# Two-layer recurrent trunk with linear-recurrence and state-space mixers and feed-forward blocks

A Trainium2 kernel in Tile, and a series of changes to it. Each change is traced through the code, then its result is given.

The kernel keeps 576 token columns in eight [128, 576] residual tiles `x` and passes them through an even mixer, an odd state-space mixer, feed-forward blocks and gated per-layer embeddings. Each product with a streamed weight is formed from high and low float32r parts in three TensorE passes that accumulate in PSUM; ScalarE and VectorE make the parts and empty the banks, and GpSimd takes some SBUF work. The odd mixer handles sixteen units in four groups: `feed` convolves two units ahead, `gate` prepares the next gate, `prelude` builds a group's shared tiles, `scan` computes a unit, and `group_out` adds a finished group into `x`. These weights are streamed by DMA through two "raw" slots. Dependencies between tiles and the limited slots of each tag order the engines, and a slot is reused only after every access to its earlier tile.

## The inputs

The reference program's inputs, by name, type and shape:

~~~text
x_prompt: float32 [1, 512, 1024]
x_sample: float32 [8, 8, 1024]
state_hgrn: float32 [1, 8, 4, 128, 128]
state_lru_h: float32 [1, 8, 512]
state_lru_conv: float32 [1, 8, 3, 512]
state_ssm: float32 [1, 8, 32, 64, 128]
state_ssm_conv: float32 [1, 8, 3, 3072]
p_prompt: float32 [2, 1, 512, 256]
p_sample: float32 [2, 8, 8, 256]
g_mix: float32 [2, 1024]
g_ffn: float32 [2, 1024]
g_ple: float32 [2, 1024]
g_final: float32 [1024]
w_even_in: float32 [1, 1024, 3072]
hgrn_lb: float32 [1, 512]
hgrn_gnorm: float32 [1, 512]
lru_conv_w: float32 [1, 4, 512]
lru_conv_b: float32 [1, 512]
lru_wa: float32 [1, 4, 128, 128]
lru_ba: float32 [1, 4, 128]
lru_wx: float32 [1, 4, 128, 128]
lru_bx: float32 [1, 4, 128]
lru_lam: float32 [1, 512]
w_even_out: float32 [1, 1024, 1024]
ssm_in: float32 [1, 1024, 5152]
ssm_conv_w: float32 [1, 4, 3072]
ssm_conv_b: float32 [1, 3072]
ssm_dt_bias: float32 [1, 32]
ssm_a_log: float32 [1, 32]
ssm_d: float32 [1, 32]
ssm_gnorm: float32 [1, 2048]
ssm_out: float32 [1, 2048, 1024]
ffn_w1: float32 [2, 1024, 2816]
ffn_w3: float32 [2, 1024, 2816]
ffn_w2: float32 [2, 2816, 1024]
ple_up: float32 [2, 256, 1024]
ple_gate: float32 [2, 1024, 1024]
~~~

## The kernel

This version passes the check below. Parts that the changes do not touch are left out, as marked.

~~~python
import math
from contextlib import ExitStack
import numpy as np
import concourse.bacc as _bacc
import concourse.bass as bass
import concourse.tile as tile
from concourse import mybir
from concourse._compat import with_exitstack
from concourse.bass_utils import run_bass_kernel_spmd
F = mybir.dt.float32
R = mybir.dt.float32r
I32 = mybir.dt.int32
U8 = mybir.dt.uint8
AF = mybir.ActivationFunctionType
OP = mybir.AluOpType
P = 128
D = 1024
KD = D // P
SEQ = 512
NB = 8
LB = 8
T = SEQ + NB * LB
HF = T // 2
NCH = SEQ // P
EPS = 1e-6
DFF = 2816
NF = DFF // P
CW = 4
LRU_C = 8.0
NH = 4
TP = (CW - 1) + SEQ + NB * (CW - 1 + LB)
TC = TP - (CW - 1)
SB0 = SEQ + CW - 1
SBW = CW - 1 + LB
NG = 4
RAW, WPRE = 2, 3
UPB, UB, YB, EB, ECB, LOOK = 1, 7, 12, 1, 1, 2
OUT_AT = {4: [(0, range(0, 4))], 5: [(0, range(4, 8))], 8: [(1, range(0, 4))], 9: [(1, range(4, 8))],
          12: [(2, range(0, 3))], 13: [(2, range(3, 5))], 14: [(2, range(5, 7))], 15: [(2, range(7, 8)), (3, range(8))]}
GT = [[4 * g, 4 * g + 1, 4 * g + 2, 4 * g + 3, 16 + g, 20 + g] for g in range(NG)]
LEVELS = (64, 32, 16, 8, 4, 2, 1)
def param_table():
    names = [("g_mix", 2 * KD), ("g_ffn", 2 * KD), ("g_ple", 2 * KD), ("g_final", KD), ("lb", 4), ("gnorm", 4),
             ("lcw", 16), ("lcb", 4), ("lba", 4), ("lbx", 4), ("lam", 4), ("scw", 96), ("scb", 24), ("sgn", 16),
             ("sd", 16), ("dtb", 1), ("alog", 1), ("lh0", 4 * NB)]
    off, at = {}, 0
    for n, w in names:
        off[n] = at
        at += w
    return off, at
PAR, NPAR = param_table()
def const_table():
    names = [("ident", P), ("ones", P), ("smask", T), ("tri", P), ("tri8", 64), ("blk", NB), ("vblk", NB), ("sel", 32), ("psel", 64)]
    off, at = {}, 0
    for n, w in names:
        off[n] = at
        at += w
    return off, at
CST, NCST = const_table()
@with_exitstack
def trunk(ctx, tc, a, stop=None):
    nc = tc.nc
    V, S, G, PE = nc.vector, nc.scalar, nc.gpsimd, nc.tensor
    cp = ctx.enter_context(tc.tile_pool(name="const", bufs=1))
    wp = ctx.enter_context(tc.tile_pool(name="weights", bufs=2))
    ac = ctx.enter_context(tc.tile_pool(name="acts", bufs=16))
    tp = ctx.enter_context(tc.tile_pool(name="tmp", bufs=2))
    pm = ctx.enter_context(tc.tile_pool(name="pmm", bufs=2, space=bass.MemoryType.PSUM))
    pq = ctx.enter_context(tc.tile_pool(name="psc", bufs=2, space=bass.MemoryType.PSUM))
    cst = cp.tile([P, NCST], F, name="cst")
    par = cp.tile([P, NPAR], F, name="par")
    x = [cp.tile([P, T], F, name=f"x{k}") for k in range(KD)]
# ... lines 73 to 77 left out
    def c_(name, w, rows=P):
        return cst[:rows, CST[name]:CST[name] + w]
# ... lines 80 to 82 left out
    def pcol(name, i=0, n=1):
        return par[:, PAR[name] + i:PAR[name] + i + n]
    def v2(t):
        return t.rearrange("p (a b) -> p a b", a=2)
    def seqs(t, w):
        return t[:, SEQ:].rearrange("p (b w) -> p b w", w=w)
    def smp_in(up):
        return up[:, SB0:].rearrange("p (b w) -> p b w", w=SBW)
    def smp_out(u):
        return smp_in(u)[:, :, :LB]
    def pad_evac(up, ps, r, buf):
        smp = smp_in(up)
        G.memset(up[:, :3], 0.0)
        G.tensor_copy(smp[:, :, :3], buf.rearrange("p (b w) -> p b w", w=3))
        V.tensor_tensor(up[:, 3:3 + HF], ps[:, 0, :], r[:, :HF], op=OP.mult)
        V.tensor_tensor(up[:, 3 + HF:3 + SEQ], ps[:, 1, :SEQ - HF], r[:, HF:SEQ], op=OP.mult)
        V.tensor_tensor(smp[:, :, 3:], ps[:, 1, SEQ - HF:].rearrange("p (b w) -> p b w", w=LB), seqs(r, LB), op=OP.mult)
    def conv_state(up, out):
        G.tensor_copy(out[:, :3], up[:, SEQ:SEQ + 3])
        G.tensor_copy(out[:, 3:].rearrange("p (b w) -> p b w", w=3), smp_in(up)[:, :, SBW - 3:])
    def tmp(tag, bufs=2, w=T, dt=F):
        return tp.tile([P, w], dt, tag=tag, name=tag, bufs=bufs)
    def bank(name="s", tag="s"):
        return pq.tile([P, 512], F, tag=tag, name=name)
    def split(src, pool, tag, scale=None, n=T, bufs=None):
        hi = pool.tile([P, n], R, tag=tag + "h", name=tag + "h", bufs=bufs)
        lo = pool.tile([P, n], R, tag=tag + "l", name=tag + "l", bufs=bufs)
        if scale is None:
            S.activation(hi, src, AF.Copy)
            V.tensor_tensor(lo, src, hi.bitcast(F), op=OP.subtract)
        else:
            S.activation(hi, src, AF.Copy, scale=scale)
            V.scalar_tensor_tensor(lo, src, scale, hi.bitcast(F), op0=OP.mult, op1=OP.subtract)
        return hi, lo
    def wraw(ap, kt):
        raw = wp.tile([P, 1024], F, tag="raw", name="wraw", bufs=RAW)[:, :kt * P]
        nc.sync.dma_start(raw, ap)
        return raw
    def wsplit(raw, kt, pool, bufs):
        hi = pool.tile([P, 1024], R, tag="whi", name="whi", bufs=bufs)[:, :kt * P]
        lo = pool.tile([P, 1024], R, tag="wlo", name="wlo", bufs=bufs)[:, :kt * P]
        S.activation(hi, raw, AF.Copy)
        V.tensor_tensor(lo, raw, hi.bitcast(F), op=OP.subtract)
        return hi, lo
    def wload(ap, kt):
        return wsplit(wraw(ap, kt), kt, wp, 2)
    def mm_half(ps, wts, acts, s, last_first=False):
        n = len(acts)
        for j, k in enumerate(reversed(range(n)) if last_first else range(n)):
            m = acts[k]
            wh, wl = wts[k // 8]
            cols = slice((k % 8) * P, (k % 8 + 1) * P)
            h, l = (t[s] if isinstance(t, tuple) else t[:, s * HF:(s + 1) * HF] for t in m)
            for i, (w, v) in enumerate(((wh, h), (wh, l), (wl, h))):
                PE.matmul(ps, w[:, cols], v, start=(j == 0 and i == 0), stop=(j == n - 1 and i == 2))
    def wtiles(ap, n):
        return [wload(ap[:, k * P:min(k + 8, n) * P], min(8, n - k)) for k in range(0, n, 8)]
    def gemm(ap, acts, by_half=True, last_first=False):
        ps = pm.tile([P, 2, 512], F, tag="mm", name="mm")
        n = len(acts)
        if not by_half:
            for k0 in range(0, n, 6):
                kt = min(6, n - k0)
                wh, wl = wload(ap[:, k0 * P:(k0 + kt) * P], kt)
                for j in range(kt):
                    k = k0 + j
                    h, l = acts[k]
                    for i, (w, m) in enumerate(((wh, h), (wh, l), (wl, h))):
                        for s in range(2):
                            PE.matmul(ps[:, s, :HF], w[:, j * P:(j + 1) * P], m[:, half(s)],
                                      start=(k == 0 and i == 0), stop=(k == n - 1 and i == 2))
            return ps[:, :, :HF]
        wts = wtiles(ap, n)
        for s in range(2):
            mm_half(ps[:, s, :HF], wts, acts, s, last_first)
        return ps[:, :, :HF]
    def chunk(c):
        return slice(c * P, (c + 1) * P) if c < NCH else slice(SEQ, T)
    def rnorm(accs, n, lo, hi, outs):
        w = hi - lo
        nch = -(-w // P)
        last = w - (nch - 1) * P
# ... lines 165 to 169 left out
        ms = tp.tile([P, nch], F, tag="ms", name="ms")
        y = tp.tile([P, nch], F, tag="ry", name="ry")
        t = tp.tile([P, nch], F, tag="rt", name="rt")
# ... lines 173 to 192 left out
    def half(s):
        return slice(s * HF, (s + 1) * HF)
    class XIn:
        def __init__(self, gname=None, gi=0, norm=True):
            self.gname, self.gi, self.norm = gname, gi, norm
            self.parts = [[[None, None], [None, None]] for _ in range(KD)]
            self.r = None
        def cut(self, s, k):
            scale = None if self.gname is None else pcol(self.gname, self.gi + k)
            hi, lo = split(x[k][:, half(s)], ac, "xa", scale=scale, n=HF)
            self.parts[k][0][s], self.parts[k][1][s] = hi, lo
        def half(self, s):
            if self.norm:
                if self.r is None:
                    self.r = tmp("rb", 2)
                acc = tp.tile([P, HF], F, tag="ach", name="ach", bufs=1)
            for k in range(KD):
                self.cut(s, k)
                if self.norm:
                    square_add(acc, x[k][:, half(s)], k == 0)
                if k % 4 == 3:
                    yield
            if self.norm:
                rnorm([acc], D, s * HF, (s + 1) * HF, [(self.r, 1.0)])
        def whole(self):
            self.r = tmp("rb", 2)
            acc = tmp("acc", 1)
            for k in range(KD):
                square_add(acc, x[k], k == 0)
                self.cut(0, k)
            rnorm([acc], D, 0, T, [(self.r, 1.0)])
            for k in range(KD):
                self.cut(1, k)
            return self
        def both(self):
            for s in range(2):
                run(self.half(s))
            return self
        @property
        def acts(self):
            return [(tuple(h), tuple(l)) for h, l in self.parts]
    def run(gen):
        for _ in gen:
            pass
    def square_add(acc, src, first):
        if first:
            S.activation(acc, src, AF.Square)
        else:
            sq = tmp("t2", 2)[:, :src.shape[-1]]
            S.activation(sq, src, AF.Square)
            V.tensor_tensor(acc, acc, sq, op=OP.add)
    def out_proj(w, acts, r=None, by_half=True, last_first=True, ms=range(KD)):
        for m in ms:
            ps = gemm(w[m], acts, by_half, last_first)
            for s in range(2):
                xh, src = x[m][:, half(s)], ps[:, s]
                if r is not None:
                    t = tmp("t1", 2)[:, :HF]
                    V.tensor_tensor(t, src, r[:, half(s)], op=OP.mult)
                    G.tensor_tensor(xh, xh, t, op=OP.add)
                else:
                    V.tensor_tensor(xh, src, xh, op=OP.add)
    def wcols(w, k0, n):
        return [w[m][:, k0 * P:(k0 + n) * P] for m in range(KD)]
    def transpose_chunks(src, dst):
        ps = bank("tr")
        for c in range(NCH):
            PE.transpose(ps[:, chunk(c)], src[:, chunk(c)], ident)
        S.activation(dst[:, :NCH, :], ps.rearrange("p (c m) -> p c m", c=NCH), AF.Copy)
        ps = bank("trs")
        PE.transpose(ps[:64, :P], src[:, SEQ:T], ident)
        S.activation(dst[:64, NCH, :], ps[:64, :P], AF.Copy)
    def even_mixer():
# ... lines 266 to 268 left out
        with ExitStack() as es:
            hp = es.enter_context(tc.tile_pool(name="even", bufs=2))
            msk = hp.tile([P, 8, P], U8, tag="msk", name="msk", bufs=1)
            raw = wp.tile([P, 1024], F, tag="raw", name="mraw", bufs=RAW)
            nc.sync.dma_start(raw, a["msk"])
            V.tensor_copy(msk.rearrange("p a b -> p (a b)"), raw)
            lbt = hp.tile([P, 16], F, tag="lbt", name="lbt", bufs=1)
# ... lines 276 to 285 left out
            gn4 = hp.tile([P, NH], F, tag="gn4", name="gn4", bufs=1)
            V.tensor_scalar(gn4, pcol("gnorm", 0, NH), 0.25, None, op0=OP.mult)
            def lru_consts():
                n = 4
                t = hp.tile([P, 40], F, tag="lruc", name="lruc", bufs=1)
# ... lines 291 to 311 left out
            lcv = hp.tile([P, NH, NB * 3], F, tag="lcv", name="lcv", bufs=1)
            nc.sync.dma_start(lcv, a["lc0"])
            lco = hp.tile([P, NH, 27], F, tag="lco", name="lco", bufs=1)
            lho = hp.tile([P, NH, 9], F, tag="lho", name="lho", bufs=1)
            lw = hp.tile([P, 8, P], F, tag="lw", name="lw", bufs=1)
            nc.sync.dma_start(lw, a["w_lru"])
            def lru(i):
                ub = gemm(w_in[20 + i], acts)
                up = hp.tile([P, TP], F, tag="up", name="up", bufs=1)
                pad_evac(up, ub, r, lcv[:, i, :])
                conv_state(up, lco[:, i, :])
                ut = hp.tile([P, TP], F, tag="lu", name="lu", bufs=1)
# ... lines 324 to 328 left out
                def gate(wi, bias):
                    ps = pm.tile([P, 2, 512], F, tag="mm", name="gate")
                    for s in range(2):
                        PE.matmul(ps[:, s, :TC // 2], lw[:, wi, :], u[:, s * (TC // 2):(s + 1) * (TC // 2)],
                                  start=True, stop=True)
                    th = hp.tile([P, TC], F, tag="lt", name="lt", bufs=3)
                    S.activation(v2(th), ps[:, :, :TC // 2], AF.Tanh, bias=bias, scale=0.5)
                    return th
# ... lines 337 to 340 left out
                av = hp.tile([P, TC], F, tag="lt", name="la", bufs=3)
# ... lines 342 to 348 left out
                st = hp.tile([P, 9], F, tag="lst", name="lst", bufs=1)
# ... lines 350 to 360 left out
                yg = hp.tile([P, T], F, tag="yo", name="yo", bufs=8)
# ... lines 362 to 366 left out
            def head(h):
                fz = gemm(w_in[4 + h], acts)
                z = hp.tile([P, T], F, tag="hz", name="hz", bufs=3)
                V.tensor_tensor(v2(z), fz, v2(r), op=OP.mult)
                t1 = hp.tile([P, T], F, tag="ht", name="ht", bufs=2)
                t2 = hp.tile([P, T], F, tag="ht", name="ht2", bufs=2)
# ... lines 373 to 383 left out
                b = hp.tile([P, T], F, tag="hb", name="hb", bufs=3)
# ... lines 385 to 387 left out
                q = hp.tile([P, T], F, tag="hq", name="hq", bufs=3)
# ... lines 389 to 396 left out
                vt = hp.tile([P, 5, P], F, tag="vt", name="vt", bufs=2)
                transpose_chunks(v, vt)
                yield
                am = hp.tile([P, SEQ + 64], F, tag="am", name="am", bufs=2)
                G.memset(am, 0.0)
                def scores(lhs, rhs, li, sample):
                    ps = bank("lev")
                    for c in range(NCH):
                        PE.matmul(ps[:, chunk(c)], lhs[:, chunk(c)], rhs[:, chunk(c)], start=True, stop=True)
                    V.copy_predicated(am[:, :SEQ].rearrange("p (c m) -> p c m", c=NCH),
                                      msk[:, li:li + 1, :].to_broadcast([P, NCH, P]),
                                      ps.rearrange("p (c m) -> p c m", c=NCH))
                    if sample:
                        ps = bank("levs")
                        PE.matmul(ps[:64, :64], lhs[:, SEQ:T], rhs[:, SEQ:T], start=True, stop=True)
                        V.copy_predicated(am[:64, SEQ:], msk[:64, li, :64], ps[:64, :64])
                scores(k, q, 7, True)
                yield
                for li, m in enumerate(LEVELS):
                    w = T if m <= 4 else SEQ
                    nb = w // (2 * m)
                    def lv(t_):
                        return t_[:, :w].rearrange("p (n h m) -> p n h m", h=2, m=m)
                    d = hp.tile([P, T], F, tag="hd", name="hd", bufs=2)
                    mt = hp.tile([P, T], F, tag="hm", name="hm", bufs=2)
# ... lines 422 to 436 left out
                g = hp.tile([P, T], F, tag="yo", name="yo", bufs=8)
# ... lines 438 to 441 left out
                eb = hp.tile([P, T], F, tag="heb", name="heb", bufs=2)
                S.activation(eb, b, AF.Exp)
                G.tensor_tensor(q, q, eb, op=OP.mult)
                d = hp.tile([P, T], F, tag="hd", name="hdk", bufs=2)
# ... lines 446 to 451 left out
                kt = hp.tile([P, 5, P], F, tag="kt", name="kt", bufs=1)
# ... lines 453 to 456 left out
                for c in range(NCH):
# ... lines 458 to 462 left out
                    ns = hp.tile([P, P], F, tag="st", name="st", bufs=2)
# ... lines 464 to 470 left out
                s0 = hp.tile([P, NB, P], F, tag="s0", name="s0", bufs=2)
# ... lines 472 to 477 left out
                vb = hp.tile([64, NB, P], F, tag="vb", name="vb", bufs=1)
# ... lines 479 to 493 left out
                o = hp.tile([P, T], F, tag="ho", name="ho", bufs=1)
# ... lines 495 to 505 left out
            def split_out(os):
                parts = [[split(o[:, half(s)], ac, "xa", n=HF) for s in range(2)] for o in os]
                return [tuple(zip(*p)) for p in parts]
            def proj_b():
                acts_b = split_out(ob)
                for m in range(KD):
                    out_proj(wcols(w_out, 4, 4), acts_b, ms=[m])
                    yield
            for _ in range(3):
                next(heads[0])
            for k in range(NH + 1):
# ... lines 517 to 524 left out
                for i in range(8):
# ... lines 526 to 528 left out
                    if todo:
                        next(fill[todo.pop(0)], None)
            out_proj(wcols(w_out, 0, 4), split_out(oa))
    def odd_mixer(xin):
        acts, r = xin.acts, xin.r
        w_in, w_out = a["w_sin"], a["w_sout"]
        with ExitStack() as es:
            hp = es.enter_context(tc.tile_pool(name="odd", bufs=2))
            kp = hp.tile([P, 137], F, tag="kp", name="kp", bufs=1)
# ... lines 538 to 543 left out
            cpads = [hp.tile([P, 2, 4, 32], F, tag=f"cpad{i}", name="cpad", bufs=1) for i in range(2)]
            for t_ in cpads:
                G.memset(t_, 0.0)
            sel = hp.tile([P, 32], R, tag="sel", name="sel", bufs=1)
            S.activation(sel, c_("sel", 32), AF.Copy)
            pd = gemm(a["w_dt"], acts)
            dt = hp.tile([P, T], F, tag="u", name="dt", bufs=UB)
            V.tensor_tensor(v2(dt), pd, v2(r), op=OP.mult)
            e = tmp("t1", 2)
            u = tmp("t1", 2)
            l = tmp("t2", 2)
            S.activation(e, dt, AF.Abs, bias=pcol("dtb"))
            S.activation(e, e, AF.Exp, scale=-1.0)
            V.tensor_scalar(u, e, 1.0, None, op0=OP.add)
            S.activation(l, u, AF.Ln)
            V.scalar_tensor_tensor(u, u, -1.0, e, op0=OP.add, op1=OP.subtract)
            V.tensor_tensor(l, l, u, op=OP.subtract)
            V.tensor_scalar(dt, dt, pcol("dtb"), 0.0, op0=OP.add, op1=OP.max)
            V.tensor_tensor(dt, dt, l, op=OP.add)
            la = tmp("t2", 2)
            V.tensor_scalar(la, dt, aneg, None, op0=OP.mult)
            cum = hp.tile([P, T], F, tag="u", name="cum", bufs=UB)
            V.tensor_tensor_scan(cum, smask, la, 0.0, op0=OP.mult, op1=OP.add)
            chl = hp.tile([P, T], R, tag="chl", name="chl", bufs=1)
            S.activation(chl, cum, AF.Copy)
            V.tensor_tensor(chl[32:64, :], cum[32:64, :], chl[32:64, :].bitcast(F), op=OP.subtract)
            wd = tmp("t2", 2)
            cp3, wp3 = (t_[:32, :SEQ].rearrange("p (c m) -> p c m", m=P) for t_ in (cum, wd))
            V.tensor_tensor(wp3, cp3[:, :, P - 1:P].to_broadcast([32, NCH, P]), cp3, op=OP.subtract)
            cs3, ws3 = (t_[:32, SEQ:].rearrange("p (c m) -> p c m", m=LB) for t_ in (cum, wd))
            V.tensor_tensor(ws3, cs3[:, :, LB - 1:LB].to_broadcast([32, NB, LB]), cs3, op=OP.subtract)
            S.activation(wd[:32, :], wd[:32, :], AF.Exp)
            tm = hp.tile([P, 3, 5, 32], F, tag="tm", name="tm", bufs=1)
            for i, (src, sc) in enumerate(((dt, 1.0), (cum, 1.0), (wd, 1.0))):
                ps = bank("tmp")
                for c in range(5):
                    cc = chunk(c)
                    n = cc.stop - cc.start
                    PE.transpose(ps[:n, c * 32:(c + 1) * 32], src[:32, cc], ident[:32, :32])
                S.activation(tm[:, i, :NCH, :], ps[:, :P].rearrange("p (c h) -> p c h", h=32), AF.Copy, scale=sc)
                S.activation(tm[:64, i, NCH, :], ps[:64, P:P + 32], AF.Copy, scale=sc)
            dtT, cuT, wT = tm[:, 0], tm[:, 1], tm[:, 2]
            pe_ = hp.tile([P, 2 * P], F, tag="dupb", name="ecp", bufs=1)[:32, :P]
# ... lines 587 to 592 left out
            ecT = hp.tile([P, 32], F, tag="ecT", name="ecT", bufs=1)
# ... lines 594 to 598 left out
            el = hp.tile([P, 12, 32], F, tag="el", name="el", bufs=1)
            S.activation(el, ps[:, :384].rearrange("p (c h) -> p c h", h=32), AF.Exp)
            def dup(src, rows=P, f=None, tag="dup"):
                n = 2 if f is None else 1
                tok = src[:rows, SEQ:] if f is None else src[:rows, SEQ + 32 * f:SEQ + 32 * f + 32]
                d = hp.tile([P, n * P], F, tag=tag, name="dup", bufs=1)
                V.tensor_copy(d[:rows].rearrange("p (f d t) -> p f d t", f=n, d=4),
                              tok.rearrange("p (f t) -> p f t", f=n)[:, :, None, :].to_broadcast([rows, n, 4, 32]))
                return d
            dws = hp.tile([P, 2, 32], F, tag="dws", name="dws", bufs=1)
            V.tensor_tensor(wd[:32, SEQ:], dt[:32, SEQ:], wd[:32, SEQ:], op=OP.mult)
            pd = dup(wd, 32, tag="dupb")
            ps = bank("dws")
            for f in range(2):
                PE.transpose(ps[:, f * 32:(f + 1) * 32], pd[:32, f * P:(f + 1) * P], ident[:32, :32])
            S.activation(dws, ps[:, :64].rearrange("p (f h) -> p f h", f=2), AF.Copy)
            def tile_of(tag, bufs, w=T, dt=F):
                return hp.tile([P, w], dt, tag=tag, name=tag, bufs=bufs)
            def unit_tile(dt=F):
                return hp.tile([P, T], dt, tag="u", name="u", bufs=UB)
            def box(tag, bufs, a_, w=P, dt=F):
                return hp.tile([P, a_, w], dt, tag=tag, name=tag, bufs=bufs)
            def conv_tile(i, out, scv, sco):
                ps = gemm(w_in[16 + i], acts)
                up = tile_of("up", UPB, TP)
                pad_evac(up, ps, r, scv)
                conv_state(up, sco)
                u = tile_of("cu", 1, TP)
                uc = u[:, :TC]
                V.tensor_scalar(uc, up[:, :TC], cw[:, i:i + 1], cb_[:, i:i + 1], op0=OP.mult, op1=OP.add)
                for k in range(1, CW):
                    V.scalar_tensor_tensor(uc, up[:, k:k + TC], cw[:, 24 * k + i:24 * k + i + 1], uc, op0=OP.mult, op1=OP.add)
                S.activation(up[:, :TC], uc, AF.Tanh)
                V.scalar_tensor_tensor(out[:, :SEQ], up[:, :SEQ], 1.0, u[:, :SEQ], op0=OP.add, op1=OP.mult)
                V.scalar_tensor_tensor(seqs(out, LB), smp_out(up), 1.0, smp_out(u), op0=OP.add, op1=OP.mult)
            class Group:
                pass
            def bc_conv(g):
                q = Group()
                q.g, q.ya = g, []
                q.scv = hp.tile([P, 6, 24], F, tag="scv", name="scv", bufs=2)
                nc.sync.dma_start(q.scv, a["sc0"][g])
                q.sco = hp.tile([P, 6, 27], F, tag="sco", name="sco", bufs=2)
                q.B = tile_of("bf", 1)
                conv_tile(16 + g, q.B, q.scv[:, 4, :], q.sco[:, 4, :])
                q.C = tile_of("cf", 2)
                conv_tile(20 + g, q.C, q.scv[:, 5, :], q.sco[:, 5, :])
                return q
            def prelude(q):
                g, Bf, Cf = q.g, q.B, q.C
                q.bt = box("bt", 1, NCH)
                ps = bank("tr")
                for c in range(NCH):
                    PE.transpose(ps[:, chunk(c)], Bf[:, chunk(c)], ident)
                S.activation(q.bt, ps.rearrange("p (c m) -> p c m", c=NCH), AF.Copy)
                q.gm = tile_of("gm", 1)
                ps = bank("g")
                for c in range(NCH):
                    PE.matmul(ps[:, chunk(c)], Bf[:, chunk(c)], Cf[:, chunk(c)], start=True, stop=True)
                V.tensor_tensor(q.gm[:, :SEQ].rearrange("p (c m) -> p c m", m=P), ps.rearrange("p (c m) -> p c m", m=P),
                                c_("tri", P)[:, None, :].to_broadcast([P, NCH, P]), op=OP.mult)
                ps = bank("gs")
                PE.matmul(ps[:64, :64], Bf[:, SEQ:], Cf[:, SEQ:], start=True, stop=True)
                V.tensor_tensor(q.gm[:64, SEQ:], ps[:64, :64], c_("tri8", 64, 64), op=OP.mult)
                q.cpad = cpads[g % 2]
                for j in range(2):
                    src = Cf[:, SEQ:].rearrange("p (i j l) -> p j i l", j=2, l=LB)[:, j]
                    G.tensor_copy(q.cpad[:, j, :, j * LB:(j + 1) * LB], src)
                bq = dup(Bf, tag="dupb")
                q.bm = hp.tile([P, 2, 4, P], R, tag="bm", name="bm", bufs=1)
                ps = bank("bts")
                for f in range(2):
                    PE.transpose(ps[:, f * P:(f + 1) * P], bq[:, f * P:(f + 1) * P], ident)
                br = tile_of("br", 1, 2 * P, R)
                S.activation(br, ps[:, :2 * P], AF.Copy)
                V.tensor_tensor(br[64:96], ps[64:96, :2 * P], br[64:96].bitcast(F), op=OP.subtract)
                for f in range(2):
                    G.tensor_tensor(q.bm[:, f], br.bitcast(F)[:, None, f * P:(f + 1) * P].to_broadcast([P, 4, P]),
                                    c_("blk", 4)[:, :, None].to_broadcast([P, 4, P]), op=OP.mult)
            def x_conv(q, m):
                xs = unit_tile()
                conv_tile(4 * q.g + m, xs, q.scv[:, m, :], q.sco[:, m, :])
                if m == 3:
                    nc.sync.dma_start(a["sco"][q.g], q.sco)
                return xs
            def z_gate(q, m):
                pz = gemm(w_in[4 * q.g + m], acts)
                zt = unit_tile()
                V.tensor_tensor(v2(zt), pz, v2(r), op=OP.mult)
                th = tmp("t1", 2)
                S.activation(th, zt, AF.Tanh, scale=0.5)
                V.scalar_tensor_tensor(zt, th, 1.0, zt, op0=OP.add, op1=OP.mult)
                return zt
            def scan(q, m, xs, sz):
                h0 = q.g * 8 + 2 * m
                hs = slice(h0, h0 + 2)
                u = 4 * q.g + m
                def chd(t_):
                    return t_.rearrange("p c (h q) -> p c h q", q=64)
                def hb(t3, c, rows=P):
                    n = c.stop - c.start
                    return t3[:rows, c, hs][:, :, :, None].to_broadcast([rows, n, 2, 64])
                s0 = box("s0", 2, NB)
                nc.sync.dma_start(s0, a["ss0"][u])
                pt = bank("xt").rearrange("p (c m) -> p c m", m=P)
                for c in range(NCH):
                    PE.transpose(pt[:, c, :], xs[:, chunk(c)], ident)
                xd = box("xd", 2, 5)
                V.tensor_tensor(chd(xd[:, :NCH]), chd(pt), hb(dtT, slice(0, NCH)), op=OP.mult)
                xh = box("xh", 1, NCH)
                G.tensor_tensor(chd(xh), chd(xd[:, :NCH]), hb(wT, slice(0, NCH)), op=OP.mult)
                pt = bank("xts").rearrange("p (c m) -> p c m", m=P)
                PE.transpose(pt[:64, 0, :], xs[:, SEQ:], ident)
                dx = dup(xs)
                for f in range(2):
# ... lines 714 to 725 left out
                for c in range(1, NCH):
                    for j in range(2):
                        o = slice(64 * j, 64 * j + 64)
                        V.scalar_tensor_tensor(st[:, c, o], st[:, c - 1, o], el[:, c, h0 + j:h0 + j + 1], pd[:, c, o],
                                               op0=OP.mult, op1=OP.add)
                nc.sync.dma_start(a["ssp"][:, h0 * 64:(h0 + 2) * 64], st[:, NCH - 1, :])
                yield
                yi = bank("yi")
                for b in range(NB):
                    PE.matmul(yi[32 * (b // 2):32 * (b // 2) + 32, :P], q.cpad[:, b % 2, b // 2, :], s0[:, b, :],
                              start=(b % 2 == 0), stop=(b % 2 == 1))
                ys = box("ys", 1, 1)
                V.tensor_tensor(chd(ys), chd(yi[:, None, :P]), ecT[:, None, hs][:, :, :, None].to_broadcast([P, 1, 2, 64]),
                                op=OP.mult)
                G.tensor_tensor(chd(s0), chd(s0), hb(el, slice(NCH, NCH + NB)), op=OP.mult)
                for f in range(2):
                    ps = bank("us").rearrange("p (j m) -> p j m", m=P)
                    for j in range(4):
                        PE.matmul(ps[:, j, :], q.bm[:, f, j, :], xr[:, f, :], start=True, stop=True)
                    V.tensor_tensor(s0[:, 4 * f:4 * f + 4], s0[:, 4 * f:4 * f + 4], ps, op=OP.add)
                nc.sync.dma_start(a["sss"][u], s0)
                es = hp.tile([64, 2, 64], F, tag="es", name="es", bufs=2)
                ps = bank("cbs")
                for j in range(2):
                    PE.matmul(ps[:64, j * 64:(j + 1) * 64], sel[:, h0 + j:h0 + j + 1].to_broadcast([P, 64]), chl[:, SEQ:],
# ... lines 751 to 754 left out
                S.activation(es, es, AF.Exp, scale=-1.0)
                V.tensor_tensor(es, es, q.gm[:64, None, SEQ:].to_broadcast([64, 2, 64]), op=OP.mult)
                E = box("E", EB, 2, SEQ)
                Ec = box("Ec", ECB, 2, SEQ - P)
                for j in range(2):
                    h = h0 + j
# ... lines 761 to 765 left out
                S.activation(E, E, AF.Exp, scale=-1.0)
                V.tensor_tensor(E, E, q.gm[:, None, :SEQ].to_broadcast([P, 2, SEQ]), op=OP.mult)
                G.tensor_tensor(Ec, Ec, q.C[:, None, P:SEQ].to_broadcast([P, 2, SEQ - P]), op=OP.mult)
                rows = [slice(64 * j, 64 * j + 64) for j in range(2)]
                yq = bank("yq", "o")
                PE.matmul(yq[:, :64], ys[:, 0, :], c_("psel", 64), start=True, stop=False)
                for j in range(2):
                    PE.matmul(yq[rows[j], :64], xd[:64, NCH, rows[j]], es[:, j, :], start=False, stop=True)
                yp = bank("yp", "o")
                for c in range(NCH):
                    for j in range(2):
                        PE.matmul(yp[rows[j], chunk(c)], xd[:, c, rows[j]], E[:, j, chunk(c)], start=True, stop=(c == 0))
                    for j in range(2 if c else 0):
                        PE.matmul(yp[rows[j], chunk(c)], st[:, c - 1, rows[j]], Ec[:, j, chunk(c - 1)], start=False, stop=True)
                sd = pcol("sd", u)
                y = xs
                V.scalar_tensor_tensor(y[:, :SEQ], y[:, :SEQ], sd, yp, op0=OP.mult, op1=OP.add)
                V.scalar_tensor_tensor(y[:, SEQ:], y[:, SEQ:], sd, yq[:, :64], op0=OP.mult, op1=OP.add)
                G.tensor_tensor(y, y, sz, op=OP.mult)
                scale = sgh[:, u:u + 1]
                last = q.g == NG - 1
                if last:
                    q.ya.append(tuple(zip(*[split(y[:, half(s)], ac, "xa", scale=scale, n=HF) for s in range(2)])))
                else:
                    hi, lo = (hp.tile([P, T], R, tag="ya", name="ya", bufs=YB) for _ in range(2))
                    S.activation(hi, y, AF.Copy, scale=scale)
                    q.ya.append((hi, lo))
                if m == 0:
                    q.acc = tmp("acc", 1)
                    S.activation(q.acc, y, AF.Square)
                else:
                    sq = tmp("t2", 2)
                    S.activation(sq, y, AF.Square)
                    V.tensor_tensor(q.acc, q.acc, sq, op=OP.add)
                if not last:
                    V.scalar_tensor_tensor(lo, y, scale, hi.bitcast(F), op0=OP.mult, op1=OP.subtract)
            def group_norm(q):
                q.rg = tmp("rb", 2)
                rnorm([q.acc], 4 * 512, 0, T, [(q.rg, 1.0)])
            def group_out(q, ms):
                out_proj(wcols(w_out, 4 * q.g, 4), q.ya, q.rg, ms=ms)
            groups, xs, zs = {}, {}, {}
            units = 4 * NG
            def feed(u):
                if u < units and u not in xs:
                    if u % 4 == 0:
                        groups[u // 4] = bc_conv(u // 4)
                    xs[u] = x_conv(groups[u // 4], u % 4)
            def gate(u):
                if u < units:
                    zs[u] = z_gate(groups[u // 4], u % 4)
            for u in range(LOOK):
                feed(u)
            prelude(groups[0])
            gate(0)
            for u in range(units):
                q = groups[u // 4]
                if u % 4 == 0 and u:
                    prelude(q)
                sc = scan(q, u % 4, xs[u], zs[u])
                next(sc)
                if u % 4 == 0 and u:
                    group_norm(groups[u // 4 - 1])
                for _ in sc:
                    pass
                if u == units - 1:
                    group_norm(q)
                feed(u + LOOK)
                gate(u + 1)
                for g_, ms in OUT_AT.get(u, []):
                    group_out(groups[g_], ms)
    def ffn(i):
        xin = XIn("g_ffn", i * KD).whole()
        acts, r = xin.acts, xin.r
        w1, w3, w2 = a["w1"][i], a["w3"][i], a["w2"][i]
        with tc.tile_pool(name=f"ffn{i}", bufs=11) as hp:
            for part in range(2):
                hs = []
                for f in range(part * 11, part * 11 + 11):
                    p1 = gemm(w1[f], acts)
                    u = tmp("t1", 2)
                    V.tensor_tensor(v2(u), p1, v2(r), op=OP.mult)
                    s = tmp("t2", 2)
                    S.activation(s, u, AF.Silu)
                    p3 = gemm(w3[f], acts)
                    V.tensor_tensor(s, s, r, op=OP.mult)
                    V.tensor_tensor(v2(s), p3, v2(s), op=OP.mult)
                    hs.append(split(s, hp, "h"))
                out_proj(wcols(w2, part * 11, 11), hs, by_half=False)
    def ple_up(i, hp):
        pa = []
        for k in range(2):
            pt = tmp("t1", 2)
            nc.sync.dma_start(pt, a["pT"][i][:, k, :])
            pa.append(split(pt, hp, "pa", bufs=2))
        ev = [[hp.tile([P, 2, HF], F, tag="ev", name="ev", bufs=8) for _ in range(KD // 2)] for _ in range(2)]
        for m in range(KD):
            pe = gemm(a["wup"][i][m], pa)
            for s in range(2):
                S.activation(ev[s][m // 2][:, m % 2, :], pe[:, s], AF.Copy, scale=0.5)
        return ev
    def ple(i, ha, ev, after):
        with tc.tile_pool(name=f"pleb{i}", bufs=KD - WPRE) as hb:
            acts = XIn(norm=False).both().acts
            wts = []
            for m in range(KD):
                raw = wraw(a["wg"][i][m], KD)
                wts.append([wsplit(raw, KD, *((ha, WPRE) if m < WPRE else (hb, KD - WPRE)))])
            def chain(s, acc):
                r = tmp("rb", 2)
                rnorm([acc[:, :HF], acc[:, HF:]], D, s * HF, (s + 1) * HF, [(r, 1.0)])
                yield
                for m in range(KD):
                    v = ev[s][m // 2][:, m % 2, :]
                    eng = G if m % 2 else V
                    eng.tensor_tensor(v, v, r[:, half(s)], op=OP.mult)
                    xs_ = x[m][:, half(s)]
                    V.scalar_tensor_tensor(xs_, v, pcol("g_ple", i * KD + m), xs_, op0=OP.mult, op1=OP.add)
                yield from after(s)
            prev = iter(())
            for s in range(2):
                acc = tmp("acc", 1)
                for j in range(KD // 2):
                    pg = pm.tile([P, 2, 512], F, tag="mm", name="mmg")
# ... lines 890 to 900 left out
    def final(s):
        acc = tp.tile([P, HF], F, tag="ach", name="ach", bufs=1)
        for k in range(KD):
            square_add(acc, x[k][:, half(s)], k == 0)
        yield
        r = tmp("rb", 2)
        rnorm([acc], D, s * HF, (s + 1) * HF, [(r, 1.0)])
        yield
        for k in range(KD):
            xs_ = x[k][:, half(s)]
            V.scalar_tensor_tensor(xs_, xs_, pcol("g_final", k), r[:, half(s)], op0=OP.mult, op1=OP.mult)
            nc.sync.dma_start(a["yT"][:, k, half(s)], xs_)
    def dump():
        for k in range(KD):
            nc.sync.dma_start(a["yT"][:, k, :], x[k])
    mid = XIn("g_mix", KD)
    for i, mixer, after in ((0, even_mixer, mid.half), (1, lambda: odd_mixer(mid), final)):
# ... lines 918 to 920 left out
        with tc.tile_pool(name=f"plea{i}", bufs=WPRE) as ha:
# ... lines 922 to 928 left out
def tilew(w):
    k, m = w.shape
    return np.ascontiguousarray(w.reshape(k // P, P, m // P, P).transpose(2, 1, 0, 3)).reshape(m // P, P, k)
def fm(v):
    return np.ascontiguousarray(v.T.reshape(-1, P, v.shape[0]).transpose(1, 0, 2))
def cols(v):
    return np.asarray(v).reshape(-1, P).T
# ... lines 936 to 955 left out
def pack(i):
# ... lines 957 to 959 left out
    def put(name, v):
        par[:, PAR[name]:PAR[name] + v.shape[1]] = v
# ... lines 962 to 974 left out
    put("dtb", cols(np.tile(i["ssm_dt_bias"][0], 4)))
    put("alog", cols(np.tile(i["ssm_a_log"][0], 4)))
    put("lh0", i["state_lru_h"][0].reshape(NB, NH, P).transpose(2, 1, 0).reshape(P, -1))
    m = {"cst": cst, "msk": msk, "par": par}
    m["xT"] = fm(np.concatenate([i["x_prompt"][0], i["x_sample"].reshape(-1, D)]))
    m["pT"] = np.stack([fm(np.concatenate([i["p_prompt"][l, 0], i["p_sample"][l].reshape(-1, 256)])) for l in range(2)])
    m["w_ein"] = tilew(i["w_even_in"][0])
    m["w_eout"] = tilew(i["w_even_out"][0])
    m["w_lru"] = np.ascontiguousarray(np.concatenate([i["lru_wa"][0], i["lru_wx"][0]]).transpose(1, 0, 2))
    for n, s in (("w1", "ffn_w1"), ("w3", "ffn_w3"), ("w2", "ffn_w2"), ("wup", "ple_up"), ("wg", "ple_gate")):
        m[n] = np.stack([tilew(i[s][l]) for l in range(2)])
    m["hg0"] = np.ascontiguousarray(i["state_hgrn"][0].transpose(1, 2, 0, 3))
    m["lc0"] = np.ascontiguousarray(i["state_lru_conv"][0].reshape(NB, 3, NH, P).transpose(3, 2, 0, 1)).reshape(P, NH, 24)
    m["w_sin"] = tilew(i["ssm_in"][0][:, :5120])
    m["w_dt"] = tilew(np.tile(i["ssm_in"][0][:, 5120:], (1, 4)))[0]
    m["w_sout"] = tilew(i["ssm_out"][0])
    m["ss0"] = np.ascontiguousarray(i["state_ssm"][0].reshape(NB, 4 * NG, P, P).transpose(1, 3, 0, 2))
    m["sc0"] = np.ascontiguousarray(i["state_ssm_conv"][0].reshape(NB, 3, 24, P).transpose(3, 2, 0, 1)).reshape(P, 24, 24)
    m["sc0"] = np.stack([m["sc0"][:, GT[g]] for g in range(NG)])
    return m
OUTS = {"yT": (P, KD, T), "hgp": (NH, P, P), "hgs": (NH, P, NB, P), "lco": (P, NH, 27), "lho": (P, NH, 9),
        "ssp": (P, 2048), "sss": (4 * NG, P, NB, P), "sco": (NG, P, 6, 27)}
def kernel(**inputs):
    m = pack(inputs)
    nc = _bacc.Bacc("TRN2", target_bir_lowering=False, num_devices=1)
    aps = {n: nc.dram_tensor(n, v.shape, mybir.dt.from_np(v.dtype), kind="ExternalInput").ap() for n, v in m.items()}
    for n, s in OUTS.items():
        aps[n] = nc.dram_tensor(n, s, F, kind="ExternalOutput").ap()
# ... lines 1003 to 1019 left out
~~~

## The check

Each version is built for the chip and then run in the instruction-level simulator with its race detector on. The run must end, and the outputs must be finite and agree with the reference within bounds. A version can fail by a data race (a PSUM bank conflict among them), a semaphore race, a deadlock, NaN or inf, wrong values, a read of memory that it has not written, or a refusal by the build. The simulator fills memory that was never written with NaN and refuses most reads of bytes that still belong to an earlier tile. Tile gives a tile its slot at its first write; tiles of one tag take their slots in the order in which the code first writes them, while other ready work may be reordered; a deadlock over slots is found when the kernel is built.

## Change 1, to the kernel above

~~~diff
--- before.py
+++ after.py
@@ -34,8 +34,9 @@
 SBW = CW - 1 + LB
 NG = 4
 RAW, WPRE = 2, 3
-UPB, UB, YB, EB, ECB, LOOK = 1, 7, 12, 1, 1, 2
-OUT_AT = {4: [(0, range(0, 4))], 5: [(0, range(4, 8))], 8: [(1, range(0, 4))], 9: [(1, range(4, 8))],
+UPB, XSB, SZB, YB, EB, ECB, LOOK, GLOOK = 1, 4, 3, 10, 1, 1, 2, 0
+PIPE = [(1, 1), (0, 1), (1, 1), (0, 1)]
+OUT_AT = {4: [(0, range(8))], 8: [(1, range(8))],
           12: [(2, range(0, 3))], 13: [(2, range(3, 5))], 14: [(2, range(5, 7))], 15: [(2, range(7, 8)), (3, range(8))]}
 GT = [[4 * g, 4 * g + 1, 4 * g + 2, 4 * g + 3, 16 + g, 20 + g] for g in range(NG)]
 LEVELS = (64, 32, 16, 8, 4, 2, 1)
@@ -152,7 +153,10 @@
                             PE.matmul(ps[:, s, :HF], w[:, j * P:(j + 1) * P], m[:, half(s)],
                                       start=(k == 0 and i == 0), stop=(k == n - 1 and i == 2))
             return ps[:, :, :HF]
-        wts = wtiles(ap, n)
+        return gemm_w(wtiles(ap, n), acts, last_first, ps)
+    def gemm_w(wts, acts, last_first=False, ps=None):
+        if ps is None:
+            ps = pm.tile([P, 2, 512], F, tag="mm", name="mm")
         for s in range(2):
             mm_half(ps[:, s, :HF], wts, acts, s, last_first)
         return ps[:, :, :HF]
@@ -547,7 +551,7 @@
             sel = hp.tile([P, 32], R, tag="sel", name="sel", bufs=1)
             S.activation(sel, c_("sel", 32), AF.Copy)
             pd = gemm(a["w_dt"], acts)
-            dt = hp.tile([P, T], F, tag="u", name="dt", bufs=UB)
+            dt = hp.tile([P, T], F, tag="sz", name="dt", bufs=SZB)
             V.tensor_tensor(v2(dt), pd, v2(r), op=OP.mult)
             e = tmp("t1", 2)
             u = tmp("t1", 2)
@@ -562,7 +566,7 @@
             V.tensor_tensor(dt, dt, l, op=OP.add)
             la = tmp("t2", 2)
             V.tensor_scalar(la, dt, aneg, None, op0=OP.mult)
-            cum = hp.tile([P, T], F, tag="u", name="cum", bufs=UB)
+            cum = hp.tile([P, T], F, tag="sz", name="cum", bufs=SZB)
             V.tensor_tensor_scan(cum, smask, la, 0.0, op0=OP.mult, op1=OP.add)
             chl = hp.tile([P, T], R, tag="chl", name="chl", bufs=1)
             S.activation(chl, cum, AF.Copy)
@@ -614,8 +618,6 @@
             S.activation(dws, ps[:, :64].rearrange("p (f h) -> p f h", f=2), AF.Copy)
             def tile_of(tag, bufs, w=T, dt=F):
                 return hp.tile([P, w], dt, tag=tag, name=tag, bufs=bufs)
-            def unit_tile(dt=F):
-                return hp.tile([P, T], dt, tag="u", name="u", bufs=UB)
             def box(tag, bufs, a_, w=P, dt=F):
                 return hp.tile([P, a_, w], dt, tag=tag, name=tag, bufs=bufs)
             def conv_tile(i, out, scv, sco):
@@ -676,20 +678,20 @@
                     G.tensor_tensor(q.bm[:, f], br.bitcast(F)[:, None, f * P:(f + 1) * P].to_broadcast([P, 4, P]),
                                     c_("blk", 4)[:, :, None].to_broadcast([P, 4, P]), op=OP.mult)
             def x_conv(q, m):
-                xs = unit_tile()
+                xs = tile_of("xs", XSB)
                 conv_tile(4 * q.g + m, xs, q.scv[:, m, :], q.sco[:, m, :])
                 if m == 3:
                     nc.sync.dma_start(a["sco"][q.g], q.sco)
                 return xs
             def z_gate(q, m):
                 pz = gemm(w_in[4 * q.g + m], acts)
-                zt = unit_tile()
+                zt = tile_of("sz", SZB)
                 V.tensor_tensor(v2(zt), pz, v2(r), op=OP.mult)
                 th = tmp("t1", 2)
                 S.activation(th, zt, AF.Tanh, scale=0.5)
                 V.scalar_tensor_tensor(zt, th, 1.0, zt, op0=OP.add, op1=OP.mult)
                 return zt
-            def scan(q, m, xs, sz):
+            def scan(q, m, xs):
                 h0 = q.g * 8 + 2 * m
                 hs = slice(h0, h0 + 2)
                 u = 4 * q.g + m
@@ -744,6 +746,7 @@
                         PE.matmul(ps[:, j, :], q.bm[:, f, j, :], xr[:, f, :], start=True, stop=True)
                     V.tensor_tensor(s0[:, 4 * f:4 * f + 4], s0[:, 4 * f:4 * f + 4], ps, op=OP.add)
                 nc.sync.dma_start(a["sss"][u], s0)
+                yield
                 es = hp.tile([64, 2, 64], F, tag="es", name="es", bufs=2)
                 ps = bank("cbs")
                 for j in range(2):
@@ -766,6 +769,7 @@
                 S.activation(E, E, AF.Exp, scale=-1.0)
                 V.tensor_tensor(E, E, q.gm[:, None, :SEQ].to_broadcast([P, 2, SEQ]), op=OP.mult)
                 G.tensor_tensor(Ec, Ec, q.C[:, None, P:SEQ].to_broadcast([P, 2, SEQ - P]), op=OP.mult)
+                yield
                 rows = [slice(64 * j, 64 * j + 64) for j in range(2)]
                 yq = bank("yq", "o")
                 PE.matmul(yq[:, :64], ys[:, 0, :], c_("psel", 64), start=True, stop=False)
@@ -781,7 +785,7 @@
                 y = xs
                 V.scalar_tensor_tensor(y[:, :SEQ], y[:, :SEQ], sd, yp, op0=OP.mult, op1=OP.add)
                 V.scalar_tensor_tensor(y[:, SEQ:], y[:, SEQ:], sd, yq[:, :64], op0=OP.mult, op1=OP.add)
-                G.tensor_tensor(y, y, sz, op=OP.mult)
+                G.tensor_tensor(y, y, zs[u], op=OP.mult)
                 scale = sgh[:, u:u + 1]
                 last = q.g == NG - 1
                 if last:
@@ -817,21 +821,26 @@
             for u in range(LOOK):
                 feed(u)
             prelude(groups[0])
-            gate(0)
+            for u in range(1 + GLOOK):
+                gate(u)
+            scans = {}
+            def step(u, n):
+                if u >= units:
+                    return
+                if u not in scans:
+                    if u % 4 == 0 and u:
+                        prelude(groups[u // 4])
+                    scans[u] = scan(groups[u // 4], u % 4, xs[u])
+                for _ in range(n):
+                    next(scans[u], None)
+            step(0, 2)
             for u in range(units):
-                q = groups[u // 4]
-                if u % 4 == 0 and u:
-                    prelude(q)
-                sc = scan(q, u % 4, xs[u], zs[u])
-                next(sc)
-                if u % 4 == 0 and u:
-                    group_norm(groups[u // 4 - 1])
-                for _ in sc:
-                    pass
-                if u == units - 1:
-                    group_norm(q)
+                for du, n in PIPE:
+                    step(u + du, n)
+                if u % 4 == 3:
+                    group_norm(groups[u // 4])
                 feed(u + LOOK)
-                gate(u + 1)
+                gate(u + 1 + GLOOK)
                 for g_, ms in OUT_AT.get(u, []):
                     group_out(groups[g_], ms)
     def ffn(i):
~~~

The change splits tag "u" into "xs" and "sz", cuts YB to 10, factors out gemm_w and interleaves neighbouring scan generators by PIPE. Two things are to be checked: whether the next group's prelude can write the single gm slot without holding "s" banks that the current scan needs before its last gm reads, and whether ten ya slots last until group_out at units 4 and 8.

At u = 3, scan 3 has run two of its four stages. The first pair of `PIPE`, (1, 1), calls `step(4, 1)`, so `prelude(groups[1])` is written before scan 3's third stage. That stage holds group 0's last reads of `q.gm`, the products into `es` and `E`. Tag "gm" has one slot, and tag "s" has two banks.

The prelude's matmuls fill bank `g`, then bank `gs`. Each is emptied only by a `V.tensor_tensor` into the new `gm`, which waits for the old one. The prelude next asks for `bts`, a third bank, and waits. Scan 3's `ps = bank("cbs")`, which feeds `es`, is written later in the same tag and queues behind `bts`. Without `cbs` there is no product of `es` with the old `gm`; the old `gm` stays, `g` and `gs` stay full, and `bts` gets no bank. The circle is closed.

The ten "ya" slots are enough: group 0's eight tiles and unit 4's two make ten before `group_out`. The deadlock stands earlier, at unit 3.

Verdict: it deadlocks.

Result: the version deadlocked.

~~~text
DeadlockException: Deadlock detected!
Tile s0_10839 (needed by I-10840, InstDMACopy from kernel.py::704) is waiting for a slot of tag 's0' (without tag= or offset=, a tile's tag is its name) of pool 'odd' (bufs=2); all of that tag's slots are held by s0_10010, s0_10294.
Tile bts_10002 (needed by I-10003, InstMatmult from kernel.py::673) is waiting for a slot of tag 's' of pool 'psc' (bufs=2); all of that tag's slots are held by g_9988, gs_9994.
Tile gm_9987 (needed by I-9993, InstTensorTensor from kernel.py::660) is waiting for a slot of tag 'gm' (without tag= or offset=, a tile's tag is its name) of pool 'odd' (bufs=1); all of that tag's slots are held by gm_8938.
[cut]
~~~

## Change 2, to the kernel above

~~~diff
--- before.py
+++ after.py
@@ -34,7 +34,7 @@
 SBW = CW - 1 + LB
 NG = 4
 RAW, WPRE = 2, 3
-UPB, UB, YB, EB, ECB, LOOK = 1, 7, 12, 1, 1, 2
+UPB, UB, EB, ECB, LOOK = 1, 15, 1, 1, 2
 OUT_AT = {4: [(0, range(0, 4))], 5: [(0, range(4, 8))], 8: [(1, range(0, 4))], 9: [(1, range(4, 8))],
           12: [(2, range(0, 3))], 13: [(2, range(3, 5))], 14: [(2, range(5, 7))], 15: [(2, range(7, 8)), (3, range(8))]}
 GT = [[4 * g, 4 * g + 1, 4 * g + 2, 4 * g + 3, 16 + g, 20 + g] for g in range(NG)]
@@ -639,19 +639,19 @@
                 q.scv = hp.tile([P, 6, 24], F, tag="scv", name="scv", bufs=2)
                 nc.sync.dma_start(q.scv, a["sc0"][g])
                 q.sco = hp.tile([P, 6, 27], F, tag="sco", name="sco", bufs=2)
-                q.B = tile_of("bf", 1)
+                q.B = tile_of("bf", 2)
                 conv_tile(16 + g, q.B, q.scv[:, 4, :], q.sco[:, 4, :])
                 q.C = tile_of("cf", 2)
                 conv_tile(20 + g, q.C, q.scv[:, 5, :], q.sco[:, 5, :])
                 return q
             def prelude(q):
                 g, Bf, Cf = q.g, q.B, q.C
-                q.bt = box("bt", 1, NCH)
+                q.bt = box("bt", 2, NCH)
                 ps = bank("tr")
                 for c in range(NCH):
                     PE.transpose(ps[:, chunk(c)], Bf[:, chunk(c)], ident)
                 S.activation(q.bt, ps.rearrange("p (c m) -> p c m", c=NCH), AF.Copy)
-                q.gm = tile_of("gm", 1)
+                q.gm = tile_of("gm", 2)
                 ps = bank("g")
                 for c in range(NCH):
                     PE.matmul(ps[:, chunk(c)], Bf[:, chunk(c)], Cf[:, chunk(c)], start=True, stop=True)
@@ -787,7 +787,7 @@
                 if last:
                     q.ya.append(tuple(zip(*[split(y[:, half(s)], ac, "xa", scale=scale, n=HF) for s in range(2)])))
                 else:
-                    hi, lo = (hp.tile([P, T], R, tag="ya", name="ya", bufs=YB) for _ in range(2))
+                    hi, lo = unit_tile(R), unit_tile(R)
                     S.activation(hi, y, AF.Copy, scale=scale)
                     q.ya.append((hi, lo))
                 if m == 0:
~~~

The change moves hi and lo from tag "ya" into "u", raises UB to 15, and gives bf, bt and gm two buffers each. Two things are to be checked: whether 15 slots cover the xs, zt, hi and lo tiles live until group_out at units 5 and 9, and whether the pools still fit in SBUF with the resized tags.

The eight hi and lo tiles of group 0 stay in "u" until `group_out` at unit 5. With `gate(6)` in that iteration, hi4, lo4, hi5, lo5, xs6, xs7 and zt6 are live as well: 8 + 7 = 15. xs5 has ended with lo5's write and zt5 with the product into `y`, so zt6 finds a slot. Group 1 gives the same sum at unit 9, with units 8 and 9 and xs10, xs11, zt10.

At the tail, group 2 holds eight until unit 15. Group 3 writes to "xa", whose sixteen slots per part hold the input until `gate(15)`. Until then xs12 to xs15 can all stay, with zt13, zt14 and zt15: again 15. zt12 ends at its product, which needs no "xa" slot, so `gate(15)` can run.

In SBUF, "u" and "ya" took 7 + 12 = 19 slots of 2304 bytes per partition; 15 now remain, 9216 bytes fewer. The second buffers add 2304 for "bf", 2048 for "bt" and 2304 for "gm", 6656 together. The pool shrinks by 2560 bytes and fits.

Verdict: it passes the check.

Result: the version passed the check.

## Change 3, to the kernel above

~~~diff
--- before.py
+++ after.py
@@ -33,9 +33,10 @@
 SB0 = SEQ + CW - 1
 SBW = CW - 1 + LB
 NG = 4
-RAW, WPRE = 2, 3
-UPB, UB, YB, EB, ECB, LOOK = 1, 7, 12, 1, 1, 2
-OUT_AT = {4: [(0, range(0, 4))], 5: [(0, range(4, 8))], 8: [(1, range(0, 4))], 9: [(1, range(4, 8))],
+RAW, WPRE, POOL_LO = 2, 3, 1
+UPB, XSB, SZB, YB, EB, ECB, LOOK, GLOOK = 1, 4, 3, 10, 1, 1, 2, 0
+PIPE = [(0, 1), (1, 2), (0, 1)]
+OUT_AT = {4: [(0, range(8))], 8: [(1, range(8))],
           12: [(2, range(0, 3))], 13: [(2, range(3, 5))], 14: [(2, range(5, 7))], 15: [(2, range(7, 8)), (3, range(8))]}
 GT = [[4 * g, 4 * g + 1, 4 * g + 2, 4 * g + 3, 16 + g, 20 + g] for g in range(NG)]
 LEVELS = (64, 32, 16, 8, 4, 2, 1)
@@ -547,7 +548,7 @@
             sel = hp.tile([P, 32], R, tag="sel", name="sel", bufs=1)
             S.activation(sel, c_("sel", 32), AF.Copy)
             pd = gemm(a["w_dt"], acts)
-            dt = hp.tile([P, T], F, tag="u", name="dt", bufs=UB)
+            dt = hp.tile([P, T], F, tag="sz", name="dt", bufs=SZB)
             V.tensor_tensor(v2(dt), pd, v2(r), op=OP.mult)
             e = tmp("t1", 2)
             u = tmp("t1", 2)
@@ -562,7 +563,7 @@
             V.tensor_tensor(dt, dt, l, op=OP.add)
             la = tmp("t2", 2)
             V.tensor_scalar(la, dt, aneg, None, op0=OP.mult)
-            cum = hp.tile([P, T], F, tag="u", name="cum", bufs=UB)
+            cum = hp.tile([P, T], F, tag="sz", name="cum", bufs=SZB)
             V.tensor_tensor_scan(cum, smask, la, 0.0, op0=OP.mult, op1=OP.add)
             chl = hp.tile([P, T], R, tag="chl", name="chl", bufs=1)
             S.activation(chl, cum, AF.Copy)
@@ -614,8 +615,6 @@
             S.activation(dws, ps[:, :64].rearrange("p (f h) -> p f h", f=2), AF.Copy)
             def tile_of(tag, bufs, w=T, dt=F):
                 return hp.tile([P, w], dt, tag=tag, name=tag, bufs=bufs)
-            def unit_tile(dt=F):
-                return hp.tile([P, T], dt, tag="u", name="u", bufs=UB)
             def box(tag, bufs, a_, w=P, dt=F):
                 return hp.tile([P, a_, w], dt, tag=tag, name=tag, bufs=bufs)
             def conv_tile(i, out, scv, sco):
@@ -676,20 +675,20 @@
                     G.tensor_tensor(q.bm[:, f], br.bitcast(F)[:, None, f * P:(f + 1) * P].to_broadcast([P, 4, P]),
                                     c_("blk", 4)[:, :, None].to_broadcast([P, 4, P]), op=OP.mult)
             def x_conv(q, m):
-                xs = unit_tile()
+                xs = tile_of("xs", XSB)
                 conv_tile(4 * q.g + m, xs, q.scv[:, m, :], q.sco[:, m, :])
                 if m == 3:
                     nc.sync.dma_start(a["sco"][q.g], q.sco)
                 return xs
             def z_gate(q, m):
                 pz = gemm(w_in[4 * q.g + m], acts)
-                zt = unit_tile()
+                zt = tile_of("sz", SZB)
                 V.tensor_tensor(v2(zt), pz, v2(r), op=OP.mult)
                 th = tmp("t1", 2)
                 S.activation(th, zt, AF.Tanh, scale=0.5)
                 V.scalar_tensor_tensor(zt, th, 1.0, zt, op0=OP.add, op1=OP.mult)
                 return zt
-            def scan(q, m, xs, sz):
+            def scan(q, m, xs):
                 h0 = q.g * 8 + 2 * m
                 hs = slice(h0, h0 + 2)
                 u = 4 * q.g + m
@@ -744,6 +743,7 @@
                         PE.matmul(ps[:, j, :], q.bm[:, f, j, :], xr[:, f, :], start=True, stop=True)
                     V.tensor_tensor(s0[:, 4 * f:4 * f + 4], s0[:, 4 * f:4 * f + 4], ps, op=OP.add)
                 nc.sync.dma_start(a["sss"][u], s0)
+                yield
                 es = hp.tile([64, 2, 64], F, tag="es", name="es", bufs=2)
                 ps = bank("cbs")
                 for j in range(2):
@@ -766,6 +766,7 @@
                 S.activation(E, E, AF.Exp, scale=-1.0)
                 V.tensor_tensor(E, E, q.gm[:, None, :SEQ].to_broadcast([P, 2, SEQ]), op=OP.mult)
                 G.tensor_tensor(Ec, Ec, q.C[:, None, P:SEQ].to_broadcast([P, 2, SEQ - P]), op=OP.mult)
+                yield
                 rows = [slice(64 * j, 64 * j + 64) for j in range(2)]
                 yq = bank("yq", "o")
                 PE.matmul(yq[:, :64], ys[:, 0, :], c_("psel", 64), start=True, stop=False)
@@ -781,7 +782,7 @@
                 y = xs
                 V.scalar_tensor_tensor(y[:, :SEQ], y[:, :SEQ], sd, yp, op0=OP.mult, op1=OP.add)
                 V.scalar_tensor_tensor(y[:, SEQ:], y[:, SEQ:], sd, yq[:, :64], op0=OP.mult, op1=OP.add)
-                G.tensor_tensor(y, y, sz, op=OP.mult)
+                G.tensor_tensor(y, y, zs[u], op=OP.mult)
                 scale = sgh[:, u:u + 1]
                 last = q.g == NG - 1
                 if last:
@@ -817,21 +818,26 @@
             for u in range(LOOK):
                 feed(u)
             prelude(groups[0])
-            gate(0)
+            for u in range(1 + GLOOK):
+                gate(u)
+            scans = {}
+            def step(u, n):
+                if u >= units:
+                    return
+                if u not in scans:
+                    if u % 4 == 0 and u:
+                        prelude(groups[u // 4])
+                    scans[u] = scan(groups[u // 4], u % 4, xs[u])
+                for _ in range(n):
+                    next(scans[u], None)
+            step(0, 2)
             for u in range(units):
-                q = groups[u // 4]
-                if u % 4 == 0 and u:
-                    prelude(q)
-                sc = scan(q, u % 4, xs[u], zs[u])
-                next(sc)
-                if u % 4 == 0 and u:
-                    group_norm(groups[u // 4 - 1])
-                for _ in sc:
-                    pass
-                if u == units - 1:
-                    group_norm(q)
+                for du, n in PIPE:
+                    step(u + du, n)
+                if u % 4 == 3:
+                    group_norm(groups[u // 4])
                 feed(u + LOOK)
-                gate(u + 1)
+                gate(u + 1 + GLOOK)
                 for g_, ms in OUT_AT.get(u, []):
                     group_out(groups[g_], ms)
     def ffn(i):
~~~

The change splits tag "u" into "xs" and "sz", cuts YB to 10, and steps neighbouring scan generators alternately by PIPE. Two things are to be checked: whether the last reads of single-slot gm and ys can run without anything queued behind the next writes of those tags, and whether ten ya slots suffice until group_out reads a whole group at units 4 and 8.

Three yields cut `scan` into four stages. `PIPE` writes stage three of unit u, then any prelude with stages one and two of unit u + 1, then stage four of unit u. Both products with `q.gm` stand in stage three. At u = 3 they, and bank `cbs`, precede `prelude(groups[1])`, so its banks `g` and `gs` wait on readers already ahead of them.

For `ys` the next write comes first: stage two of u + 1 writes it, and `PE.matmul(yq[:, :64], ys[:, 0, :], ...)` of unit u follows in stage four. The waiting write holds `yi`, one of two "s" banks. Both `us` tiles pass in turn through the other, each freed by its addition into `s0`. Stage four takes `yq` and `yp` from tag "o" and no "s" bank, so the old `ys` is read and freed.

Group 0 puts eight tiles in "ya", and unit 4's stage four adds two: ten. `group_out(groups[0], range(8))` follows in that iteration, before unit 5 writes its pair. Unit 8 repeats the sum for group 1, and group 3 uses "xa". Its splits wait until `gate(15)` has read the input held there, so xs12 to xs15 fill the four "xs" slots; zt12 ends at its product, so zt13, zt14 and zt15 fit the three of "sz".

Verdict: it passes the check.

Result: the version passed the check.

## Change 4, on top of change 3

~~~diff
--- before.py
+++ after.py
@@ -123,7 +123,8 @@
         hi = pool.tile([P, 1024], R, tag="whi", name="whi", bufs=bufs)[:, :kt * P]
         lo = pool.tile([P, 1024], R, tag="wlo", name="wlo", bufs=bufs)[:, :kt * P]
         S.activation(hi, raw, AF.Copy)
-        V.tensor_tensor(lo, raw, hi.bitcast(F), op=OP.subtract)
+        eng = G if kt == 4 and POOL_LO else V
+        eng.tensor_tensor(lo, raw, hi.bitcast(F), op=OP.subtract)
         return hi, lo
     def wload(ap, kt):
         return wsplit(wraw(ap, kt), kt, wp, 2)
@@ -153,7 +154,10 @@
                             PE.matmul(ps[:, s, :HF], w[:, j * P:(j + 1) * P], m[:, half(s)],
                                       start=(k == 0 and i == 0), stop=(k == n - 1 and i == 2))
             return ps[:, :, :HF]
-        wts = wtiles(ap, n)
+        return gemm_w(wtiles(ap, n), acts, last_first, ps)
+    def gemm_w(wts, acts, last_first=False, ps=None):
+        if ps is None:
+            ps = pm.tile([P, 2, 512], F, tag="mm", name="mm")
         for s in range(2):
             mm_half(ps[:, s, :HF], wts, acts, s, last_first)
         return ps[:, :, :HF]
@@ -861,12 +865,15 @@
     def ple_up(i, hp):
         pa = []
         for k in range(2):
-            pt = tmp("t1", 2)
+            pt = wp.tile([P, 1024], F, tag="raw", name="pt", bufs=RAW)[:, :T]
             nc.sync.dma_start(pt, a["pT"][i][:, k, :])
             pa.append(split(pt, hp, "pa", bufs=2))
         ev = [[hp.tile([P, 2, HF], F, tag="ev", name="ev", bufs=8) for _ in range(KD // 2)] for _ in range(2)]
         for m in range(KD):
-            pe = gemm(a["wup"][i][m], pa)
+            if m % 4 == 0:
+                wh, wl = wload(a["wup"][i][m // 4], 8)
+            o = slice((m % 4) * 2 * P, (m % 4 + 1) * 2 * P)
+            pe = gemm_w([(wh[:, o], wl[:, o])], pa)
             for s in range(2):
                 S.activation(ev[s][m // 2][:, m % 2, :], pe[:, s], AF.Copy, scale=0.5)
         return ev
@@ -989,6 +996,7 @@
     m["w_lru"] = np.ascontiguousarray(np.concatenate([i["lru_wa"][0], i["lru_wx"][0]]).transpose(1, 0, 2))
     for n, s in (("w1", "ffn_w1"), ("w3", "ffn_w3"), ("w2", "ffn_w2"), ("wup", "ple_up"), ("wg", "ple_gate")):
         m[n] = np.stack([tilew(i[s][l]) for l in range(2)])
+    m["wup"] = np.ascontiguousarray(m["wup"].reshape(2, 2, 4, P, 2 * P).transpose(0, 1, 3, 2, 4)).reshape(2, 2, P, 8 * P)
     m["hg0"] = np.ascontiguousarray(i["state_hgrn"][0].transpose(1, 2, 0, 3))
     m["lc0"] = np.ascontiguousarray(i["state_lru_conv"][0].reshape(NB, 3, NH, P).transpose(3, 2, 0, 1)).reshape(P, NH, 24)
     m["w_sin"] = tilew(i["ssm_in"][0][:, :5120])
~~~

The change sends the lo subtraction of four-tile weights to GpSimd, stages pt in tag "raw", and loads wup as two packed blocks used through gemm_w. Two things are to be checked: whether the repacked m["wup"] and the slice o give each m its own two weight tiles, and whether raw, whi and wlo slots are released in time for later loads in ple_up.

`tilew` turns each `ple_up` matrix into eight [128, 256] tiles, one per m, with the two weight tiles side by side. The reshape to (2, 2, 4, P, 2 * P) sets m = 4b + j, and the transpose puts j after the partition, so block b holds tile m at columns 256j to 256j + 255. `ple_up` loads block m // 4, and `o` starts at 256 · (m % 4). In `mm_half`, k = 0 and 1 use `wts[0]` and columns 0–127 and 128–255 of that slice. Each m gets its own weights.

The two `pt` tiles take the two "raw" slots and leave after the reads in `split`, whose "pah" and "pal" have two slots for two calls. The block loads then take "raw". "whi" and "wlo" have two slots each for two blocks, freed after m = 3 and m = 7. The products drain into `ev`, eight tiles in eight slots, so no release waits on a later load.

The moved subtraction touches only SBUF, and the Trainium skill's "GPSIMD Engine Reference" gives ordinary elementwise work as fp32.

Verdict: it passes the check.

Result: the version passed the check.

## Change 5, on top of change 3

~~~diff
--- before.py
+++ after.py
@@ -33,9 +33,9 @@
 SB0 = SEQ + CW - 1
 SBW = CW - 1 + LB
 NG = 4
-RAW, WPRE, POOL_LO = 2, 3, 1
+RAW, WPRE = 2, 3
 UPB, XSB, SZB, YB, EB, ECB, LOOK, GLOOK = 1, 4, 3, 10, 1, 1, 2, 0
-PIPE = [(0, 1), (1, 2), (0, 1)]
+PIPE = [(1, 1), (0, 1), (1, 1), (0, 1)]
 OUT_AT = {4: [(0, range(8))], 8: [(1, range(8))],
           12: [(2, range(0, 3))], 13: [(2, range(3, 5))], 14: [(2, range(5, 7))], 15: [(2, range(7, 8)), (3, range(8))]}
 GT = [[4 * g, 4 * g + 1, 4 * g + 2, 4 * g + 3, 16 + g, 20 + g] for g in range(NG)]
@@ -861,7 +861,7 @@
     def ple_up(i, hp):
         pa = []
         for k in range(2):
-            pt = tmp("t1", 2)
+            pt = wp.tile([P, 1024], F, tag="raw", name="pt", bufs=RAW)[:, :T]
             nc.sync.dma_start(pt, a["pT"][i][:, k, :])
             pa.append(split(pt, hp, "pa", bufs=2))
         ev = [[hp.tile([P, 2, HF], F, tag="ev", name="ev", bufs=8) for _ in range(KD // 2)] for _ in range(2)]
~~~

The change reorders PIPE so that the next unit's scan advances one stage before the current one, drops POOL_LO, and stages pt in tag "raw". Two things are to be checked: whether pt can share the two raw slots with the weight loads around ple_up, and whether the current scan can finish reading single-slot gm when the next group's prelude is written ahead of those reads.

Tag "raw" has two slots of 1024 columns, and each `pt` writes and reads only its first 576. The two `pt` tiles leave after the two reads in `split`, whose "pah" and "pal" have two slots each for two calls. The weight loads of `ple_up` come after them, and the first two take the slots once those reads are done. This sharing holds.

`gm` has one slot. At u = 3 the first pair of `PIPE`, (1, 1), calls `step(4, 1)`, which writes `prelude(groups[1])`. Scan 3 has done two stages; its products of `es` and `E` with the old `q.gm` stand in its third, written afterwards by (0, 1). The prelude fills `g` and `gs`, both banks of tag "s". Only writes into the new `gm` empty them, and these wait for the old `gm`.

`bts` now waits for a bank. Scan 3's `cbs`, on which `es` depends, comes later in tag "s" and waits behind `bts`. So `es` is never multiplied by the old `gm`, the old `gm` is never released, `g` and `gs` are never emptied, and the build finds a deadlock.

Verdict: it deadlocks.

Result: the version deadlocked.

~~~text
DeadlockException: Deadlock detected!
Tile s0_10839 (needed by I-10840, InstDMACopy from kernel.py::701) is waiting for a slot of tag 's0' (without tag= or offset=, a tile's tag is its name) of pool 'odd' (bufs=2); all of that tag's slots are held by s0_10010, s0_10294.
Tile bts_10002 (needed by I-10003, InstMatmult from kernel.py::670) is waiting for a slot of tag 's' of pool 'psc' (bufs=2); all of that tag's slots are held by g_9988, gs_9994.
Tile gm_9987 (needed by I-9993, InstTensorTensor from kernel.py::657) is waiting for a slot of tag 'gm' (without tag= or offset=, a tile's tag is its name) of pool 'odd' (bufs=1); all of that tag's slots are held by gm_8938.
[cut]
~~~
